# A change to a kernel

A Trainium2 kernel in raw Bass for eight cores. Each change is traced through the code before it is run; then its result is given, and at the end why.

## The reference

~~~python
import math
import jax, jax.numpy as jnp
from jax import lax
import numpy as np
D_MODEL = 2048
BATCH = 4
SEQ = 4096
DEPTH = 1
N_DIFF_HEADS = 6
HEAD_DIM = 128
V_HEAD_DIM = 2 * HEAD_DIM
ATTN_QK_WIDTH = N_DIFF_HEADS * 2 * HEAD_DIM
ATTN_V_WIDTH = N_DIFF_HEADS * V_HEAD_DIM
LAYER_INDEX = 1
LAMBDA_INIT = 0.8 - 0.6 * math.exp(-0.3 * (LAYER_INDEX - 1))
Q_BLOCK = 128
ROPE_THETA = 500000.0
ROT_DIM = HEAD_DIM // 4
N_FOURIER_GROUPS = 4
FOURIER_GROUP_DIM = 128
FOURIER_WIDTH = N_FOURIER_GROUPS * FOURIER_GROUP_DIM
Q_END = ATTN_QK_WIDTH
K_END = Q_END + ATTN_QK_WIDTH
V_END = K_END + ATTN_V_WIDTH
F_END = V_END + FOURIER_WIDTH
GA_END = F_END + D_MODEL
GF_END = GA_END + D_MODEL
IN_WIDTH = GF_END
D_FF = ((8 * D_MODEL // 3 + 255) // 256) * 256
RMS_EPS = 1e-5
kernel_name = "gated_diffattn_fnet_hybrid_block"
def rmsnorm(x, g):
    xf = x.astype(jnp.float32)
    y = xf * lax.rsqrt(jnp.mean(xf * xf, axis=-1, keepdims=True) + RMS_EPS)
    return (y * g.astype(jnp.float32)).astype(x.dtype)
def rope_tables(seq_len, dtype):
    pos = jnp.arange(seq_len, dtype=jnp.float32)
    inv_freq = ROPE_THETA ** (-jnp.arange(0, ROT_DIM, 2, dtype=jnp.float32) / ROT_DIM)
    ang = pos[:, None] * inv_freq[None, :]
    cos = jnp.cos(ang)[None, :, None, None, :].astype(dtype)
    sin = jnp.sin(ang)[None, :, None, None, :].astype(dtype)
    return cos, sin
def partial_rope(x, cos, sin):
    xr, xp = x[..., :ROT_DIM], x[..., ROT_DIM:]
    x1, x2 = xr[..., : ROT_DIM // 2], xr[..., ROT_DIM // 2:]
    rot = jnp.concatenate([x1 * cos - x2 * sin, x2 * cos + x1 * sin], axis=-1)
    return jnp.concatenate([rot, xp], axis=-1)
def diff_attention(q, k, v, lam):
    b, s = q.shape[0], q.shape[1]
    n_blk = s // Q_BLOCK
    scale = 1.0 / math.sqrt(HEAD_DIM)
    qb = jnp.moveaxis(q.reshape(b, n_blk, Q_BLOCK, N_DIFF_HEADS, 2, HEAD_DIM), 1, 0)
    def one_block(qblk):
        sc = jnp.einsum('bqhcd,bkhcd->bhcqk', qblk, k).astype(jnp.float32) * scale
        p = jax.nn.softmax(sc, axis=-1)
        a = (p[:, :, 0] - lam * p[:, :, 1]).astype(v.dtype)
        return jnp.einsum('bhqk,bkhe->bqhe', a, v)
    o = lax.map(one_block, qb)
    return jnp.moveaxis(o, 0, 1).reshape(b, s, N_DIFF_HEADS, V_HEAD_DIM)
def fourier_mix(f):
    ff = jnp.fft.fft2(f.astype(jnp.float32), axes=(1, 3), norm="ortho")
    return jnp.real(ff).astype(f.dtype)
def setup_inputs(seed: int = 0) -> dict:
    key = jax.random.key(seed)
    ks = jax.random.split(key, 16)
    f32 = jnp.float32
    def dense(k, fan_in, fan_out):
        return jax.random.normal(k, (fan_in, fan_out), f32) * fan_in ** -0.5
    return {
        "x": jax.random.normal(ks[0], (BATCH, SEQ, D_MODEL), f32),
        "g_mix": 1.0 + 0.02 * jax.random.normal(ks[1], (D_MODEL,), f32),
        "w_in": dense(ks[2], D_MODEL, IN_WIDTH),
        "lambda_q1": 0.1 * jax.random.normal(ks[3], (HEAD_DIM,), f32),
        "lambda_k1": 0.1 * jax.random.normal(ks[4], (HEAD_DIM,), f32),
        "lambda_q2": 0.1 * jax.random.normal(ks[5], (HEAD_DIM,), f32),
        "lambda_k2": 0.1 * jax.random.normal(ks[6], (HEAD_DIM,), f32),
        "g_subln": 1.0 + 0.02 * jax.random.normal(ks[7], (V_HEAD_DIM,), f32),
        "w_attn_branch": dense(ks[8], ATTN_V_WIDTH, D_MODEL),
        "w_four_branch": dense(ks[9], FOURIER_WIDTH, D_MODEL),
        "w_out": dense(ks[10], D_MODEL, D_MODEL),
        "g_ffn": 1.0 + 0.02 * jax.random.normal(ks[11], (D_MODEL,), f32),
        "w_gate": dense(ks[12], D_MODEL, D_FF),
        "w_up": dense(ks[13], D_MODEL, D_FF),
        "w_down": dense(ks[14], D_FF, D_MODEL),
        "g_final": 1.0 + 0.02 * jax.random.normal(ks[15], (D_MODEL,), f32),
    }
def reference(x, g_mix, w_in, lambda_q1, lambda_k1, lambda_q2, lambda_k2, g_subln,
              w_attn_branch, w_four_branch, w_out, g_ffn, w_gate, w_up, w_down, g_final):
    b, s, _ = x.shape
    cos, sin = rope_tables(s, x.dtype)
    lam = (jnp.exp(jnp.sum(lambda_q1.astype(jnp.float32) * lambda_k1.astype(jnp.float32)))
           - jnp.exp(jnp.sum(lambda_q2.astype(jnp.float32) * lambda_k2.astype(jnp.float32)))
           + LAMBDA_INIT)
    for _ in range(DEPTH):
        h = rmsnorm(x, g_mix)
        z = h @ w_in
        q = z[..., :Q_END].reshape(b, s, N_DIFF_HEADS, 2, HEAD_DIM)
        k = z[..., Q_END:K_END].reshape(b, s, N_DIFF_HEADS, 2, HEAD_DIM)
        v = z[..., K_END:V_END].reshape(b, s, N_DIFF_HEADS, V_HEAD_DIM)
        f = z[..., V_END:F_END].reshape(b, s, N_FOURIER_GROUPS, FOURIER_GROUP_DIM)
        gate_a = jax.nn.sigmoid(z[..., F_END:GA_END])
        gate_f = jax.nn.sigmoid(z[..., GA_END:GF_END])
        q = partial_rope(q, cos, sin)
        k = partial_rope(k, cos, sin)
        o = diff_attention(q, k, v, lam)
        o = rmsnorm(o, g_subln) * (1.0 - LAMBDA_INIT)
        branch_a = o.reshape(b, s, ATTN_V_WIDTH) @ w_attn_branch
        fm = fourier_mix(f).reshape(b, s, FOURIER_WIDTH)
        branch_f = fm @ w_four_branch
        merged = gate_a * branch_a + gate_f * branch_f
        x = x + merged @ w_out
        h2 = rmsnorm(x, g_ffn)
        x = x + (jax.nn.silu(h2 @ w_gate) * (h2 @ w_up)) @ w_down
    return rmsnorm(x, g_final)
~~~

## The kernel

This version passes the check below. Parts that the changes do not touch are left out, as marked.

~~~python
import contextlib
import math
import numpy as np
import ml_dtypes
import concourse.bass as bass
import concourse.mybir as mybir
from concourse.bass_utils import run_bass_kernel_spmd
F32 = mybir.dt.float32
BF16 = mybir.dt.bfloat16
AF = mybir.ActivationFunctionType
ALU = mybir.AluOpType
AX = mybir.AxisListType
D = 2048
S_FULL = 4096
T_OWN = 2048
NH = 6
# ... lines 17 to 35 left out
        key = ('dma', op.sem) if op.is_dma else op.eng
# ... lines 37 to 41 left out
class Sched:
# ... lines 43 to 65 left out
    def _add_wait(self, op, d, kind, force=False):
        w = self.waited[op.eng]
        if d.is_dma:
            key = ('dma', d.sem)
# ... lines 70 to 73 left out
            op.waits.append((key, val, None))
        else:
# ... lines 76 to 83 left out
            op.waits.append((key, None, d))
    def _deps(self, op, reads, writes):
# ... lines 86 to 102 left out
        for d, kind in deps:
            if d is op or (kind == 'waw' and op.is_dma and d.is_dma and op.sem == d.sem):
# ... lines 105 to 114 left out
    def op(self, eng, fn, reads=(), writes=()):
        o = self._new(eng, fn, False, None)
        self._deps(o, reads, writes)
        return o
    def dma(self, eng, fn, reads=(), writes=(), sem=None):
        self.dma_cnt[sem] = self.dma_cnt.get(sem, 0) + 1
        o = self._new(eng, fn, True, sem)
        o.dval = self.dma_cnt[sem]
        self._deps(o, reads, writes)
        return o
# ... lines 125 to 140 left out
    def emit(self):
# ... lines 142 to 148 left out
        with contextlib.ExitStack() as st:
# ... lines 150 to 167 left out
            def _(eng):
                run('pe', eng)
            @block.scalar
            def _(eng):
                run('act', eng)
            @block.vector
            def _(eng):
                run('dve', eng)
            @block.gpsimd
            def _(eng):
                run('pool', eng)
            @block.sync
            def _(eng):
                run('sp', eng)
def build_nc(dbg=False, stop_after=None):
    nc = bass.Bass("TRN2", target_bir_lowering=False)
    S = Sched(nc)
    def din(name, shape):
        return nc.dram_tensor(name, shape, F32, kind="ExternalInput").ap()
    def dscr(name, shape, dt):
        kind = "ExternalOutput" if (dbg and name in dbg) else "Internal"
        return nc.dram_tensor(name, shape, dt, kind=kind).ap()
    xT = din("xT", [16, 128, S_FULL])
    w_z = din("w_z", [68, 128, 16, 128])
# ... lines 192 to 197 left out
    sgn = din("sgn", [128, 1])
# ... lines 199 to 202 left out
    rope_c = din("rope_c", [128, S_FULL])
    rope_s = din("rope_s", [128, S_FULL])
    dft_c = nc.dram_tensor("dft_c", [T_OWN, 1024], BF16, kind="ExternalInput").ap()
    dft_s = nc.dram_tensor("dft_s", [T_OWN, 1024], BF16, kind="ExternalInput").ap()
    dft_cd = din("dft_cd", [128, 4, 128])
    out = nc.dram_tensor("out", [16, 128, T_OWN], F32, kind="ExternalOutput").ap()
    q_scr = dscr("q_scr", [12, 128, T_OWN], BF16)
# ... lines 210 to 215 stand in the diff
    yT_scr = dscr("yT_scr", [4, 128, 4, 512], BF16)
    x2_scr = dscr("x2_scr", [16, 4, 128, 512], F32)
    x3_scr = dscr("x3_scr", [16, 2, 128, 512], F32)
# ... lines 219 to 225 stand in the diff
        S.op('pe', lambda e: e.transpose(out=o, in_=i, identity=idn), reads, writes)
    def act(o, i, func, reads, writes, scale=1.0, bias=None, accum=None):
        kw = {}
        if bias is not None:
            kw['bias'] = bias
        if accum is not None:
            kw['accum_out'] = accum
        S.op('act', lambda e: e.activation(out=o, in_=i, func=func, scale=scale, **kw), reads, writes)
    def tt(eng, o, a, b, op, reads, writes):
        S.op(eng, lambda e: e.tensor_tensor(out=o, in0=a, in1=b, op=op), reads, writes)
    def ts(eng, o, a, s1, s2, op0, op1, reads, writes):
        if s2 is None:
            S.op(eng, lambda e: e.tensor_scalar(out=o, in0=a, scalar1=s1, scalar2=None, op0=op0), reads, writes)
        else:
            S.op(eng, lambda e: e.tensor_scalar(out=o, in0=a, scalar1=s1, scalar2=s2, op0=op0, op1=op1), reads, writes)
    def stt(eng, o, a, s, b, op0, op1, reads, writes):
        S.op(eng, lambda e: e.scalar_tensor_tensor(out=o, in0=a, scalar=s, in1=b, op0=op0, op1=op1), reads, writes)
    def cp(eng, o, i, reads, writes):
        if eng == 'act':
            S.op('act', lambda e: e.copy(out=o, in_=i), reads, writes)
        else:
            S.op(eng, lambda e: e.tensor_copy(out=o, in_=i), reads, writes)
    def recip(o, i, reads, writes):
        S.op('dve', lambda e: e.reciprocal(out=o, in_=i), reads, writes)
    def dma(q, o, i, reads, writes, sem):
        S.dma(q, lambda e: e.dma_start(out=o, in_=i), reads, writes, sem)
    def bcast_rows(ap_row, n):
        return bass.AP(ap_row.tensor, ap_row.offset, [[0, 128], [1, n]])
    def load_kblock(q, tile3, src3, k_tot, t0, tn, reads, writes, sem, ksplit=4):
        for k0 in range(0, k_tot, ksplit):
            k1 = min(k_tot, k0 + ksplit)
            dma(q, tile3[:, k0:k1, :], src3[k0:k1, :, t0:t0 + tn].rearrange("k p t -> p k t"), reads, writes, sem)
    def store_kblock(q, dst3, tile3, k_tot, t0, tn, reads, writes, sem, ksplit=4):
        for k0 in range(0, k_tot, ksplit):
            k1 = min(k_tot, k0 + ksplit)
            dma(q, dst3[k0:k1, :, t0:t0 + tn].rearrange("k p t -> p k t"), tile3[:, k0:k1, :], reads, writes, sem)
    def load_blk(q, tile3, scr4, blk, k_tot, reads, writes, sem, ksplit=8):
        for k0 in range(0, k_tot, ksplit):
            k1 = min(k_tot, k0 + ksplit)
            dma(q, tile3[:, k0:k1, :], scr4[blk, :, k0:k1, :], reads, writes, sem)
    def store_blk(q, scr4, tile3, blk, k_tot, reads, writes, sem, ksplit=8):
        for k0 in range(0, k_tot, ksplit):
            k1 = min(k_tot, k0 + ksplit)
            dma(q, scr4[blk, :, k0:k1, :], tile3[:, k0:k1, :], reads, writes, sem)
    def load_w(tile3, w2, r0, k_tot, c0, cn, writes, sem, ksplit=4):
        for k0 in range(0, k_tot, ksplit):
            k1 = min(k_tot, k0 + ksplit)
            dma('pool', tile3[:, k0:k1, :],
                w2[r0 + k0 * 128:r0 + k1 * 128, c0:c0 + cn].rearrange("(k p) n -> p k n", p=128), [], writes, sem)
    es = contextlib.ExitStack()
    def sb(name, shape, dt):
        return es.enter_context(nc.sbuf_tensor(name, shape, dt))
    def ps(name, shape, dt=F32):
        return es.enter_context(nc.psum_tensor(name, shape, dt))
    phase_tiles = []
    def T(name="t"):
        t = S.tile(name)
        phase_tiles.append(t)
        return t
    def Ts(n, name="t"):
        return [T(name) for _ in range(n)]
    def end_phase():
        nonlocal es
        S.barrier(phase_tiles)
# ... lines 290 to 297 left out
    if not stop('A'):
        hopf = [sb(f"b_h{i}", [128, 8, 2, 1024], F32) for i in range(2)]
        hop = [b[:].rearrange("p k a n -> p (k a n)").bitcast(BF16).rearrange("p (k c n) -> p k c n", k=8, c=8) for b in hopf]
        t_hop = [[Ts(8) for _ in range(8)] for _ in range(2)]
# ... lines 302 to 306 left out
        sqb = [sb(f"b_sq{i}", [128, 512], F32) for i in range(3)]; t_sqb = Ts(3)
        rpb = sb("b_rp", [128, 2, 1024], F32); t_rp = T()
        acc = sb("b_a", [128, 1024], F32); ta = Ts(2)
        gm = sb("b_gm", [128, 16], F32); sg = sb("b_sg", [128, 1], F32); onesb = sb("b_on", [128, 128], F32); epb = sb("b_ep", [128, 1], F32); t_c = T()
        pz = [ps(f"b_pz{i}", [128, 512]) for i in range(8)]; t_pz = Ts(8)
        cnt = {'wr': 0, 'wc': 0, 'out': 0, 'tm': 0, 'sq': 0, 'ws': 0, 'pz': 0}
        def rget(key, bufs, tiles):
            j = cnt[key] % len(bufs)
            cnt[key] += 1
            return bufs[j], tiles[j], f"b_{key}{j}"
        dma('sp', gm[:], g_mix, [], [t_c], 'b_g')
# ... lines 318 to 342 stand in the diff
                bw += [(w_f[0], w_f[1]), (w_f[2], w_f[3])]
            else:
                prev = [x for x in plan[:i] if x[0] == 'u']
                if not prev or prev[-1][2] != m:
                    bw += [(w_z[m[0]], w_z[m[1]])]
        bws = {'i': 0, 'u': 0}
        bslot = {}
        def bw_issue(n=1):
            for _ in range(n):
# ... lines 352 to 356 left out
                for q_ in range(2):
                    dst = b[:, 2 * q_:2 * q_ + 2, :, :].rearrange("p a k n -> p (a k n)")
# ... lines 359 to 361 left out
        def bw_next():
            i = bws['u']
            bws['u'] += 1
            return bslot.pop(i)
# ... lines 366 to 368 left out
            return pz[j], t_pz[j]
        def form_gen(P, hold=()):
            Hf, H, th = hopf[P % 2], hop[P % 2], t_hop[P % 2]
            nx = [0]
            def x_issue(upto, rd=()):
                while nx[0] < min(upto, 16):
                    i = nx[0]
# ... lines 376 to 386 stand in the diff
                    if i == 0:
                        act(acc[:, sl], src, AF.Square, tsrc, [ta[j]])
                    else:
                        b, t, _ = rget('sq', sqb, t_sqb)
                        act(b[:], src, AF.Square, tsrc, [t])
                        if prev is not None:
                            tt('dve', *prev)
                        prev = (acc[:, sl], acc[:, sl], b[:], ALU.add, [t, ta[j]], [ta[j]])
                    yield
            tt('dve', *prev)
            yield
            for j in range(2):
                PR, tpr = pzget()
                S.op('pe', lambda e, PR=PR, j=j: e.matmul(PR[:], lhsT=onesb[:], rhs=acc[:, j * 512:(j + 1) * 512], start=True, stop=True), [t_c, ta[j]], [tpr])
                act(acc[:, j * 512:(j + 1) * 512], PR[:], AF.Ln, [tpr, t_c], [ta[j]], scale=1.0 / D, bias=epb[:, 0:1])
                act(acc[:, j * 512:(j + 1) * 512], acc[:, j * 512:(j + 1) * 512], AF.Exp, [ta[j]], [ta[j]], scale=-0.5)
            yield
            ts('dve', acc[:, 512:1024], acc[:, 512:1024], sg[:, 0:1], None, ALU.mult, None, [ta[1], t_c], [ta[1]])
            for k in range(8):
                t_ = th[k]
                for a in range(2):
                    gk = gm[:, k + 8 * a:k + 8 * a + 1]
                    dst = H[:, k, 4 * a:4 * a + 2, :].rearrange("p c n -> p (c n)")
                    stt('dve', dst, Hf[:, k, a, :], gk, acc[:], ALU.mult, ALU.mult, t_[4 * a:4 * a + 4] + [t_c] + ta, t_[4 * a:4 * a + 4])
                yield
# ... lines 412 to 419 stand in the diff
            if what == 1:
                b, t, _ = rget('ws', wsb, t_ws)
                tt('dve', b[:].rearrange("p k n -> p (k n)"), V[:, 0, :], V[:, 3, :], ALU.add, [tw], [t])
                return {1: (b[:], t)}
            b, t, _ = rget('wc', wcb, t_wc)
            o = b[:].rearrange("p q k n -> p q (k n)")
            if what == 5:
                tt('dve', o, V[:, 0:3:2, :], V[:, 1:4:2, :], ALU.add, [tw], [t])
                return {5: (b[:, 0], t), 2: (b[:, 1], t)}
            tt('dve', o, V[:, 1:3, :], V[:, 3::-3, :], ALU.subtract, [tw], [t])
            return {7: (b[:, 0], t), 6: (b[:, 1], t)}
        def rope(src, tsrc, P, j, dst, tdst):
            pc, tpc, _ = rget('tm', tmb, t_tm)
            px, tpx, _ = rget('tm', tmb, t_tm)
            sl = slice(j * 512, (j + 1) * 512)
# ... lines 435 to 438 left out
        def dest(m, P):
            c0 = P * 1024
# ... lines 441 to 452 left out
        bg = {'g': None, 'rate': 0.0, 'acc': 0.0}
        def step(all_=False):
            bg['acc'] += bg['rate']
            while bg['g'] is not None and (all_ or bg['acc'] >= 1.0):
                bg['acc'] -= 1.0
                try:
                    next(bg['g'])
                except StopIteration:
                    bg['g'] = None
                    bg['acc'] = 0.0
# ... lines 463 to 469 stand in the diff
        for i_, _ in enumerate(form_gen(0)):
            if i_ in (16, 24):
                bw_issue(1)
        units = [i for i, x in enumerate(plan) if x[0] == 'u']
        cur = None
        comb = {}
        rp_cur = [None]
# ... lines 477 to 481 left out
        for i, (kd, P, m) in enumerate(plan):
            H = hop[P % 2]
            th = t_hop[P % 2]
            if kd == 'f':
# ... lines 486 to 488 left out
                for tp_ in range(2):
                    O, tO, so = rget('out', outb, t_out)
                    for q in range(2):
                        sl = slice((tp_ * 2 + q) * 128, (tp_ * 2 + q + 1) * 128)
# ... lines 493 to 505 left out
            ops = {3: (cur[0][:, 0], cur[1]), 4: (cur[0][:, 3], cur[1]), **comb}
            hidx = {2: 0, 5: 5, 1: 3, 3: 7, 4: 4, 6: 2, 7: 6}
            nu = [x for x in units if x > i]
            nxt = None
            fresh = False
            if nu:
                fresh = plan[nu[0]][2] != m
# ... lines 513 to 527 stand in the diff
                rope_load(P)
            B1, B2, B3, B4 = [pzget() for _ in range(4)]
            def prod(n, bk, first):
                Wn, twn = ops[n]
                Pb, tp = bk
                c = hidx[n]
                for k in range(8):
                    mm(Pb[:], Wn[:, k, :], H[:, k, c, :], first and k == 0, k == 7, [twn, th[k][c]], [tp], True)
            X, tX, _ = rget('tm', tmb, t_tm)
            Y, tY, _ = rget('tm', tmb, t_tm)
# ... lines 538 to 583 left out
            for O, tO, so, mi in ((O1, tO1, so1, m[0]), (O2, tO2, so2, m[1])):
                _, dst, td = dest(mi, P)
                late.append(lambda O=O, tO=tO, so=so, dst=dst, td=td: store(O, tO, so, dst, td))
            if nu:
                _, Pn, mn = plan[nu[0]]
                if mn[0] < 24 and mn[0] % 12 < 6 and rp_cur[0] != Pn:
                    rope_load(Pn)
            if nu and fresh:
                bw_issue(1)
                if nxt:
                    cur, comb = nxt, ncomb
                else:
                    cur = None
        for f_ in late:
# ... lines 598 to 631 stand in the diff
        S.op('dve', lambda e: e.reduce_sum(out=lam_s[:, 1:2], in_=lam_w[:, 1, :], axis=AX.X), [t_lam], [t_lam])
        act(lam_s[:, 2:4], lam_s[:, 0:2], AF.Exp, [t_lam], [t_lam])
        tt('dve', lam_s[:, 4:5], lam_s[:, 3:4], lam_s[:, 2:3], ALU.subtract, [t_lam], [t_lam])
        ts('dve', lam_s[:, 5:6], lam_s[:, 4:5], -LAMBDA_INIT, None, ALU.add, None, [t_lam], [t_lam])
        ts('dve', gss[:], gsb[:], 1.0 - LAMBDA_INIT, None, ALU.mult, None, [t_gs], [t_gs])
        neg_lam = lam_s[:, 5:6]
        scale = 1.0 / math.sqrt(128.0)
        csteps = [(h, qb) for h in range(NH) for qb in range(4)]
        def rows_of(i):
            r = [(2 * (i // 4), (i % 4) * 16, 0, 16), (2 * (i // 4), 64 + (i % 4) * 16, 16, 16)]
            a = i * 96
            done_ = 0
            while done_ < 96:
                z, o = (a + done_) // 128, (a + done_) % 128
                n = min(128 - o, 96 - done_)
# ... lines 647 to 756 stand in the diff
        tab = [[sb(f"d_t{i}{w}", [128, 16, 512], BF16) for w in range(2)] for i in range(2)]; t_tab = [Ts(2) for _ in range(2)]
        cdb = sb("d_cd", [128, 4, 128], BF16); cdf = sb("d_cdf", [128, 4, 128], F32); t_cd = T()
        xs_ = [sb(f"d_x{i}", [128, 4, 512], BF16) for i in range(2)]; t_xs_ = Ts(2)
        a2 = [sb(f"d_a{i}", [128, 2, 512], F32) for i in range(2)]; t_a2 = [Ts(2) for _ in range(2)]
        yst = [sb(f"d_y{i}", [128, 2, 512], BF16) for i in range(2)]; t_y = Ts(2)
        pab = [ps(f"d_pab{i}", [128, 512]) for i in range(6)]; t_pab = Ts(6)
        py = [ps(f"d_py{i}", [128, 512]) for i in range(2)]; t_py = Ts(2)
        for c0 in range(0, 16, 8):
            dma('sp', fsb[:, c0:c0 + 8, :], f_scr[c0 * 128:(c0 + 8) * 128, :].rearrange("(c p) n -> p c n", p=128), d_f, [t_f], 'd_f')
        dma('sp', cdf[:], dft_cd, [], [t_cd], 'd_cd')
# ... lines 767 to 774 left out
        for rb in range(2):
            for g in range(4):
                X = xs_[gi % 2]; tX = t_xs_[gi % 2]
                for w in range(2):
                    PP = []
                    for hf in range(2):
                        P = pab[bi % 6]; tp = t_pab[bi % 6]; bi += 1
# ... lines 782 to 799 left out
    K1 = 1024
    BASE = 16512
    def at(name, off, shape, dt):
        return nc.alloc_sbuf_tensor_at(name, shape, dt, offset=BASE + off)
    def rt(name, off, size):
        return S.region(name, off, off + size)
    class Ring:
        def __init__(self, name, off, n, shape, dt, step):
            self.name = name; self.n = n; self.off = off; self.step = step
            self.buf = [at(f"{name}{i}", off + i * step, shape, dt) for i in range(n)]
            self.t = [rt(f"{name}{i}", off + i * step, step) for i in range(n)]
            self.i = 0
        def get(self):
            j = self.i % self.n
            self.i += 1
            return self.buf[j], self.t[j], f"{self.name}{j}"
# ... lines 816 to 822 left out
    CST = 212832 - 1024 - 8 * K1
    g_ffn_s = at("k_gffn", CST, [128, 16], F32)
    g_fin_s = at("k_gfin", CST + 64, [128, 16], F32)
    eps_s = at("k_eps", CST + 128, [128, 1], F32)
    ones_f = at("k_ones", CST + 256, [128, 128], F32)
    t_cst = rt("k_cst", CST, 1024)
    Rb = at("k_R", CST + 1024, [128, 4, 512], F32)
    t_R = [rt("k_R", CST + 1024 + i * 2048, 2048) for i in range(4)]
    dma('sp', g_ffn_s[:], g_ffn, [], [t_cst], 'k_cst')
    dma('sp', g_fin_s[:], g_final, [], [t_cst], 'k_cst')
# ... lines 833 to 839 stand in the diff
    for p in range(2):
        for dc in range(16):
            wq.append((w_o[dc], 16))
    for p in range(2):
        for ff in range(44):
            wq.append((w_gu[ff][:, 0:16, :], 16))
            wq.append((w_gu[ff][:, 16:32, :], 16))
        for dc in range(16):
            wq.append((w_dn[dc][:, 0:16, :], 16))
            wq.append((w_dn[dc][:, 16:32, :], 16))
# ... lines 850 to 865 left out
    for _ in range(6):
        w_issue()
    on_all = at("e_on", 0, [128, 4, 12, 512], BF16)
    y_all = at("e_y", 48 * K1, [128, 4, 4, 512], BF16)
    t_on_ = [rt("e_on", i * 12 * K1, 12 * K1) for i in range(4)]
    t_y_ = [rt("e_y", 48 * K1 + i * 4 * K1, 4 * K1) for i in range(4)]
    mT = at("e_m", 64 * K1, [128, 4, 16, 512], BF16)
    t_mT = [[rt("e_m", 64 * K1 + (tb * 16 + k) * K1, K1) for k in range(16)] for tb in range(4)]
    gring = Ring("eg", 128 * K1, 2, [128, 2, 4, 512], BF16, 8 * K1)
    xring = Ring("ex", 144 * K1, 4, [128, 512], F32, 2 * K1)
# ... lines 876 to 883 stand in the diff
        dma('sp', on_all[:, tb, :, :], oT_scr[tb], [d_oT[tb]], [t_on_[tb]], f"e_on{tb}")
        dma('sp', y_all[:, tb, :, :], yT_scr[tb], [d_yT[tb]], [t_y_[tb]], f"e_y{tb}")
    for dc in range(16):
        W, tw = w_next()
        G, tg = g_cur
        if dc + 1 < 16:
            g_cur = load_gates(dc + 1)
        for tb in range(4):
            PA, tpa = bank()
            PF, tpf = bank()
            for k in range(12):
                mm(PA[:], W[:, k, :], on_all[:, tb, k, :], k == 0, k == 11, [tw, t_on_[tb]], [tpa])
            for k in range(4):
                mm(PF[:], W[:, 12 + k, :], y_all[:, tb, k, :], k == 0, k == 3, [tw, t_y_[tb]], [tpf])
            M1, t1, _ = te.get()
            M2, t2, _ = te.get()
            tt('dve', M1[:], PA[:], G[:, 0, tb, :], ALU.mult, [tpa, tg], [t1])
# ... lines 901 to 906 stand in the diff
    def make_R(tb, pb):
        P, tp = pb
        S.op('pe', lambda e: e.matmul(P[:], lhsT=ones_f[:], rhs=Rb[:, tb, :], start=True, stop=True), [t_cst, t_R[tb]], [tp])
    def fin_R(tb, pb):
        P, tp = pb
        act(Rb[:, tb, :], P[:], AF.Ln, [tp, t_cst], [t_R[tb]], scale=1.0 / D, bias=eps_s[:, 0:1])
        act(Rb[:, tb, :], Rb[:, tb, :], AF.Exp, [t_R[tb]], [t_R[tb]], scale=-0.5)
    def ssq_acc(tb, xv, tx, first, ring):
        if first:
            act(Rb[:, tb, :], xv, AF.Square, [tx], [t_R[tb]])
        else:
            q, tq, _ = ring.get()
# ... lines 919 to 932 left out
    def h_form(p, k):
        th = h_state['t']
        tmpb, t_tb, _ = tmp.get()
# ... lines 936 to 939 left out
        for (kk, j, dst, td) in ((k, 0, B11, th[0][k]), (k + 8, 1, B22, th[1][k]), (k, 1, B12, t_tb), (k + 8, 0, B21, t_tb)):
# ... lines 941 to 957 left out
    for i, (p, dc, j) in enumerate(seq):
# ... lines 959 to 963 left out
        X, tx = xl.pop((p, dc, j))
        P, tp = bank()
# ... lines 966 to 971 left out
        if j == 1:
            w_issue()
            if p == 1:
                if dc == 1:
                    for q in range(2):
                        pb = bank()
# ... lines 978 to 985 left out
    for q in range(2, 4):
        pb = bank()
        make_R(q, pb)
        fin_R(q, pb)
    aT = at("g_a", 64 * K1, [128, 44, 1024], BF16)
    x3T = at("h_x3", 0, [128, 16, 1024], F32)
    fin_q = []
    def fin_one(dc, j):
        v, tv, sv = tmp.get()
# ... lines 995 to 1000 left out
    def combine(g, u, lst):
# ... lines 1002 to 1006 left out
        for n in lst:
            x, y, op, rd = spec[n]
            b, t, _ = wcr.get()
# ... lines 1010 to 1012 left out
    for hf in range(2):
# ... lines 1014 to 1018 left out
        for ff in range(44):
# ... lines 1020 to 1023 left out
            def prod(n, bk, first, last):
                Wn, twn = ops[n]
                P, tp = bk
# ... lines 1027 to 1031 left out
            X, tX, _ = gr.get()
            Y, tY, _ = gr.get()
            Z, tZ, _ = tmp.get()
# ... lines 1035 to 1068 left out
        for dc in range(16):
            ws = [w_next() for _ in range(3)]
            x2b = []
            for j in range(2):
                v, tv, sv = tmp.get()
# ... lines 1074 to 1077 left out
            for j in range(2):
                P, tp = bank()
# ... lines 1080 to 1082 left out
                v, tv = x2b[j]
# ... lines 1084 to 1095 left out
        for j in range(2):
            pb = bank()
# ... lines 1098 to 1102 left out
        for dc in range(16):
# ... lines 1104 to 1189 left out
~~~

## The check

Each version is built for the chip and then run in the instruction-level simulator with its race detector on. The run must end, and the outputs must be finite and agree with the reference within bounds. A version can fail by a data race, a semaphore race, a deadlock, NaN or inf, wrong values, a read of memory that it has not written, or a refusal by the build. The simulator fills memory that was never written with NaN and refuses most reads of bytes that still belong to an earlier tile.

## Change 1, to the kernel above

~~~diff
--- before.py
+++ after.py
@@ -210,6 +210,8 @@
     k_scr = dscr("k_scr", [12, 128, S_FULL], BF16)
     vT_scr = dscr("vT_scr", [12, 128, S_FULL], BF16)
     f_scr = dscr("f_scr", [T_OWN, F_W], BF16)
+    hT_scr = dscr("hT_scr", [2, 128, 16, 512], BF16)
+    z_scr = dscr("z_scr", [32, 2, 128, 512], F32)
     ga_scr = dscr("ga_scr", [4, 128, 16, 512], BF16)
     gf_scr = dscr("gf_scr", [4, 128, 16, 512], BF16)
     oT_scr = dscr("oT_scr", [4, 128, 12, 512], BF16)
@@ -219,7 +221,7 @@
     def dtiles(n):
         return S.tiles(n, "dr")
     d_qT = dtiles(2); d_kT = dtiles(4); d_v = dtiles(4); d_f = dtiles(4)
-    d_ga = dtiles(4); d_gf = dtiles(4); d_oT = dtiles(4); d_yT = dtiles(4)
+    d_hT = dtiles(2); d_z = dtiles(2); d_ga = dtiles(4); d_gf = dtiles(4); d_oT = dtiles(4); d_yT = dtiles(4)
     def mm(o, l, r, st, sp, reads, writes, cont=False):
         S.op('pe', lambda e: e.matmul(o, lhsT=l, rhs=r, start=st, stop=sp, skip_group_check=cont), reads, writes)
     def tr(o, i, idn, reads, writes):
@@ -318,25 +320,27 @@
         dma('sp', sg[:], sgn, [], [t_c], 'b_g')
         S.op('dve', lambda e: e.memset(onesb[:], 1.0), [], [t_c])
         S.op('dve', lambda e: e.memset(epb[:], EPS), [], [t_c])
-        NA = 15
         own = list(range(12))
         for i in range(6):
             own += [12 + 2 * i, 13 + 2 * i]
         own_m = [(2 * i, 2 * i + 1) for i in range(34)]
-        oth_m = [(2 * i, 2 * i + 1) for i in range(6, 18)]
-        def schedule(P0, ms, a, b):
-            n = len(ms)
-            seq_ = [('u', P0, m) for m in ms[:a]]
-            seq_.insert(1, ('f', P0, None))
-            a_ = [('u', P0 + 1, m) for m in ms[:a]]
-            a_.insert(1, ('f', P0 + 1, None))
-            seq_ += a_
-            for m in ms[a:n - b]:
-                seq_ += [('u', P0, m), ('u', P0 + 1, m)]
-            seq_ += [('u', P0, m) for m in ms[n - b:]]
-            seq_ += [('u', P0 + 1, m) for m in ms[n - b:]]
-            return seq_
-        plan = schedule(0, own_m, NA, NA) + schedule(2, oth_m, 12, 0)
+        gates_m = own_m[18:]
+        oth_m = [(2 * i, 2 * i + 1) for i in list(range(12, 18)) + list(range(9, 12)) + list(range(6, 9))]
+        sh_m = own_m[12:16]
+        tail_m = own_m[16:18] + own_m[9:12] + own_m[3:6] + own_m[0:3] + own_m[6:9]
+        plan = [('u', 0, m) for m in gates_m]
+        plan.insert(1, ('f', 0, None))
+        for m in sh_m:
+            plan += [('u', 0, m), ('u', 1, m)]
+        plan.append(('f', 1, None))
+        plan += [('u', 0, m) for m in tail_m]
+        plan += [('u', 1, m) for m in tail_m[::-1]]
+        for P_ in (2, 3):
+            plan += [('u', P_, m) for m in oth_m]
+            plan.append(('f', P_, None))
+        first_of = {}
+        for x in plan:
+            first_of.setdefault(x[1], x)
         bw = []
         for i, (kd, P, m) in enumerate(plan):
             if kd == 'f':
@@ -376,11 +380,13 @@
                     k, a = i % 8, i // 8
                     dma('sp', Hf[:, k, a, :], xT[i, :, P * 1024:(P + 1) * 1024], list(rd), th[k][4 * a:4 * a + 4], f'b_x{P % 2}_{i}')
                     nx[0] += 1
-            x_issue(7, hold)
+            la = 7 if P == 0 else 4
+            x_issue(la, hold)
             prev = None
+            pend = []
             for i in range(16):
                 k, a = i % 8, i // 8
-                x_issue(i + 8)
+                x_issue(i + la + 1)
                 for j in range(2):
                     sl = slice(j * 512, (j + 1) * 512)
                     src, tsrc = Hf[:, k, a, sl], th[k][4 * a + 2 * j:4 * a + 2 * j + 2]
@@ -412,8 +418,20 @@
                 Hk = H[:, k, :, :]
                 tt('dve', Hk[:, 3, :], Hk[:, 0, :], Hk[:, 5, :], ALU.add, [t_[0], t_[5]], [t_[3]])
                 tt('dve', Hk[:, 2:7:4, :], Hk[:, 0:6:5, :], Hk[:, 1:5:3, :], ALU.add, [t_[0], t_[1], t_[4], t_[5]], [t_[2], t_[6]])
-                tt('dve', Hk[:, 7:3:-3, :], Hk[:, 1:5:3, :], Hk[:, 5::-5, :], ALU.subtract, [t_[0], t_[1], t_[4], t_[5]], [t_[7], t_[4]])
+                def last(Hk=Hk, t_=t_):
+                    tt('dve', Hk[:, 7:3:-3, :], Hk[:, 1:5:3, :], Hk[:, 5::-5, :], ALU.subtract, [t_[0], t_[1], t_[4], t_[5]], [t_[7], t_[4]])
+                if P == 1:
+                    for a in range(2):
+                        dma('sp', hT_scr[:, :, k + 8 * a, :].rearrange("t p n -> p t n"), Hk[:, 4 * a:4 * a + 2, :], t_[4 * a:4 * a + 2], d_hT, f'b_hs{k % 2}')
+                    pend.append(last)
+                    if len(pend) > 2:
+                        pend.pop(0)()
+                else:
+                    last()
                 yield
+            for f_ in pend:
+                f_()
+            yield
         def combine_b(w, what):
             W, tw = w
             V = W[:].rearrange("p q k n -> p q (k n)")
@@ -463,7 +481,7 @@
         def start_form(P, n, hold=()):
             step(True)
             bg['g'] = form_gen(P, hold)
-            bg['rate'] = 51.0 / (4 * n - 3)
+            bg['rate'] = 52.0 / (4 * n - 3)
             bg['acc'] = 1.0
             step()
         bw_issue(1)
@@ -513,15 +531,14 @@
                 if fresh and not any(plan[q][0] == 'f' for q in range(i, nu[0])):
                     nxt = bw_next()
             ncomb = {}
-            if P % 2 == 1 and m == (own_m if P == 1 else oth_m)[0]:
+            if (kd, P, m) == first_of[P]:
                 step(True)
-            if i == units[0]:
-                start_form(1, NA - 1, (t_hop[0][7][4],))
-            elif P == 1 and m == own_m[-NA]:
-                start_form(2, NA)
-            elif P == 2 and m == oth_m[0]:
-                step(True)
-                start_form(3, 12)
+                if P == 0:
+                    start_form(1, 15, (t_hop[0][7][4],))
+                elif P == 2:
+                    start_form(3, 12)
+            if P == 1 and m == tail_m[-1]:
+                start_form(2, 13)
             kinds = (dest(m[0], P)[0], dest(m[1], P)[0])
             is_rope = kinds[0] in ('q', 'k') and (m[0] % 12) < 6
             if is_rope and rp_cur[0] != P:
@@ -598,34 +615,41 @@
             f_()
         end_phase()
     if not stop('A') and not stop('B'):
-        kT = [sb(f"c_k{i}", [128, 2, S_FULL], BF16) for i in range(2)]; t_k = Ts(2)
-        vh = [sb(f"c_v{i}", [128, 32, 256], BF16) for i in range(2)]; t_v = Ts(2)
+        kT = [sb(f"c_k{i}", [128, 2, S_FULL], BF16) for i in range(2)]; t_k = [Ts(2) for _ in range(2)]
+        vb = sb("c_v", [128, 32, 256], BF16); t_v = Ts(4)
         qh = [sb(f"c_q{i}", [128, 2, 512], BF16) for i in range(2)]; t_q = Ts(2)
+        p1b = [sb(f"c_p1{i}", [128, S_FULL], BF16) for i in range(3)]; t_p1 = [Ts(2) for _ in range(3)]
+        p2b = [sb(f"c_p2{i}", [128, S_FULL], BF16) for i in range(2)]; t_p2 = [Ts(2) for _ in range(2)]
+        aT = [sb(f"c_a{i}", [128, 32, 512], BF16) for i in range(2)]; t_aT = [[Ts(4) for _ in range(2)] for _ in range(2)]
+        hg = sb("c_h", [128, 16, 512], BF16); t_hg = T()
+        wg = [sb(f"c_w{i}", [128, 16, 128], BF16) for i in range(3)]; t_wg = Ts(3)
+        zo = [sb(f"c_z{i}", [128, 512], F32) for i in range(3)]; t_zo = Ts(3)
+        lac = [sb(f"c_l{i}", [128, 2, 4], F32) for i in range(2)]; t_lac = Ts(2)
+        rl = [sb(f"c_r{i}", [128, 4], F32) for i in range(2)]; t_rl = Ts(2)
         ones = sb("c_ones", [128, 128], BF16); t_ones = T()
-        pT4 = sb("c_p4", [128, 8, 512], BF16); t_p = Ts(8)
-        gs2 = [sb(f"c_gs2{i}", [128, 2, 512], BF16) for i in range(2)]; t_gs2 = Ts(2)
-        gs1 = [sb(f"c_gs1{i}", [128, 512], BF16) for i in range(2)]; t_gs1 = Ts(2)
         lam_in = sb("c_lam", [128, 4, 128], F32); t_lam = T()
         lam_w = sb("c_lamw", [128, 2, 128], F32)
         lam_s = sb("c_lams", [128, 8], F32)
         gsb = sb("c_gs", [128, 2], F32); gss = sb("c_gss", [128, 2], F32); t_gs = T()
         epsb = sb("c_eps", [128, 1], F32)
-        rr = sb("c_rr", [128, 512], F32); t_rr = T()
-        oa = sb("c_oa", [128, 2, 512], F32); t_oa = T()
-        ob = sb("c_ob", [128, 2, 512], F32); t_ob = T()
         oo = sb("c_oo", [128, 2, 512], F32); t_oo = T()
         sq = sb("c_sq", [128, 2, 512], BF16); t_sq = T()
         rstd = sb("c_rstd", [128, 512], F32); t_rstd = T()
-        ssb = sb("c_ssb", [128, 512], F32); t_ssb = T()
+        sgc = sb("c_sg", [128, 1], F32)
         on = [sb(f"c_on{i}", [128, 2, 512], BF16) for i in range(2)]; t_on = Ts(2)
-        psc = [ps(f"c_sc{i}", [128, 512]) for i in range(3)]; t_sc = Ts(3)
-        pacc = [[ps(f"c_acc{s}{j}", [128, 512]) for j in range(2)] for s in range(2)]
-        t_acc = [Ts(2) for _ in range(2)]
-        psm = ps("c_psm", [128, 512]); t_psm = T()
+        psc = [ps(f"c_sc{i}", [128, 1024]) for i in range(2)]; t_sc = Ts(2)
+        pacc = [ps(f"c_acc{j}", [128, 512]) for j in range(2)]; t_acc = Ts(2)
+        pg = [ps(f"c_pg{j}", [128, 512]) for j in range(2)]; t_pg = Ts(2)
+        pgi = [0]
+        def pgget():
+            j = pgi[0] % 2
+            pgi[0] += 1
+            return pg[j], t_pg[j]
         S.op('dve', lambda e: e.memset(ones[:], 1.0), [], [t_ones])
         S.op('dve', lambda e: e.memset(epsb[:], EPS), [], [t_gs])
         dma('sp', lam_in[:].rearrange("p a b -> p (a b)"), bass.AP(lams.tensor, 0, [[0, 128], [1, 512]]), [], [t_lam], 'c_lam')
         dma('sp', gsb[:], g_sub, [], [t_gs], 'c_gs')
+        dma('sp', sgc[:], sgn, [], [t_gs], 'c_gs')
         tt('dve', lam_w[:, 0, :], lam_in[:, 0, :], lam_in[:, 1, :], ALU.mult, [t_lam], [t_lam])
         tt('dve', lam_w[:, 1, :], lam_in[:, 2, :], lam_in[:, 3, :], ALU.mult, [t_lam], [t_lam])
         S.op('dve', lambda e: e.reduce_sum(out=lam_s[:, 0:1], in_=lam_w[:, 0, :], axis=AX.X), [t_lam], [t_lam])
@@ -647,110 +671,158 @@
                 r.append((2 * z + 1 if z < 3 else 6 + z - 3, o, 32 + done_, n))
                 done_ += n
             return r
-        def c_load_kv(h):
+        def c_load_k(h):
             b = h % 2
             for c in range(2):
                 for (m, o, p0, n) in rows_of(2 * h + c):
-                    dma('sp', kT[b][p0:p0 + n, c, :], k_scr[m, o:o + n, :], d_kT, [t_k[b]], f'c_k{b}')
-            for c0 in range(0, 32, 8):
-                S.dma('sp', lambda e, c0=c0: e.dma_start_transpose(out=vh[b][:, c0:c0 + 8, :], in_=vT_scr[2 * h:2 * h + 2, :, c0 * 128:(c0 + 8) * 128].rearrange("a p n -> (a p) n")),
-                      d_v, [t_v[b]], f'c_v{b}')
+                    dma('sp', kT[b][p0:p0 + n, c, :], k_scr[m, o:o + n, :], d_kT, [t_k[b][c]], f'b_x1_{4 + 2 * b + c}')
+        def c_load_v(h, j):
+            S.dma('sp', lambda e: e.dma_start_transpose(out=vb[:, 8 * j:8 * j + 8, :], in_=vT_scr[2 * h:2 * h + 2, :, j * 1024:(j + 1) * 1024].rearrange("a p n -> (a p) n")),
+                  d_v, [t_v[j]], f'b_x1_{j}')
         def c_load_q(si):
             h, qb = csteps[si]
             for c in range(2):
                 for (m, o, p0, n) in rows_of(2 * h + c):
                     dma('sp', qh[si % 2][p0:p0 + n, c, :], q_scr[m, o:o + n, qb * 512:(qb + 1) * 512], [d_qT[qb // 2]], [t_q[si % 2]], f'c_q{si % 2}')
-        c_load_kv(0)
-        c_load_q(0)
-        items = [(si, c, kc) for si in range(len(csteps)) for c in range(2) for kc in range(32)]
-        def rec_S(i):
-            si, c, kc = items[i]
+        NG = len(csteps) * 32
+        def rec_S(G):
+            si, r = G // 32, G % 32
+            qt, c, ch = r // 8, (r // 4) % 2, r % 4
+            h = csteps[si][0]
+            for n in range(2):
+                k0 = ch * 1024 + n * 512
+                mm(psc[G % 2][:, n * 512:(n + 1) * 512], qh[si % 2][:, c, qt * 128:(qt + 1) * 128], kT[h % 2][:, c, k0:k0 + 512], True, True,
+                   [t_k[h % 2][c], t_q[si % 2]], [t_sc[G % 2]])
+        def rec_exp(G):
+            it, r = G // 8, G % 8
+            c, ch = r // 4, r % 4
+            P, tp = (p1b[it % 3], t_p1[it % 3]) if c == 0 else (p2b[it % 2], t_p2[it % 2])
+            act(P[:, ch * 1024:(ch + 1) * 1024], psc[G % 2][:], AF.Exp, [t_sc[G % 2]], [tp[ch // 2], t_lac[it % 2]], scale=scale,
+                accum=lac[it % 2][:, c, ch:ch + 1])
+        def combine_p(it):
+            si, qt = it // 4, it % 4
+            assert si < 2 or si - 2 in pv_done
+            L, tL = lac[it % 2], t_lac[it % 2]
+            R, tR = rl[it % 2], t_rl[it % 2]
+            P1, tp1 = p1b[it % 3], t_p1[it % 3]
+            P2, tp2 = p2b[it % 2], t_p2[it % 2]
+            S.op('dve', lambda e: e.reduce_sum(out=R[:, 0:2], in_=L[:], axis=AX.X), [tL], [tR])
+            recip(R[:, 2:4], R[:, 0:2], [tR], [tR])
+            ts('dve', R[:, 3:4], R[:, 3:4], neg_lam, None, ALU.mult, None, [tR, t_lam], [tR])
+            for hf in range(2):
+                sl = slice(hf * 2048, (hf + 1) * 2048)
+                ts('dve', P2[:, sl], P2[:, sl], R[:, 3:4], None, ALU.mult, None, [tR, tp2[hf]], [tp2[hf]])
+                ts('dve', P1[:, sl], P1[:, sl], R[:, 2:3], None, ALU.mult, None, [tR, tp1[hf]], [tp1[hf]])
+                tt('dve', P1[:, sl], P1[:, sl], P2[:, sl], ALU.add, [tp1[hf], tp2[hf]], [tp1[hf]])
+                A, tA = aT[si % 2], t_aT[si % 2][hf][qt]
+                S.dma('sp', lambda e, A=A, P1=P1, sl=sl, hf=hf, qt=qt: e.dma_start_transpose(out=A[:, 16 * hf:16 * hf + 16, qt * 128:(qt + 1) * 128], in_=P1[:, sl]),
+                      [tp1[hf]], [tA], f'b_x0_{(si % 2) * 8 + qt * 2 + hf}')
+        def pv_gen(si):
             h, qb = csteps[si]
-            mm(psc[i % 3][:], kT[h % 2][:, c, kc * 128:(kc + 1) * 128], qh[si % 2][:, c, :], True, True,
-               [t_k[h % 2], t_q[si % 2]], [t_sc[i % 3]])
-        def epi1a(si):
+            A, tA = aT[si % 2], t_aT[si % 2]
+            for kc in range(32):
+                for j in range(2):
+                    mm(pacc[j][:], vb[:, kc, j * 128:(j + 1) * 128], A[:, kc, :], kc == 0, kc == 31, [t_v[kc // 8]] + tA[kc // 16], [t_acc[j]])
+                    yield 1
+                if qb == 3 and h + 1 < NH and kc % 8 == 7:
+                    c_load_v(h + 1, kc // 8)
+            pv_done.add(si)
             for j in range(2):
-                stt('dve', oo[:, j, :], ob[:, j, :], neg_lam, oa[:, j, :], ALU.mult, ALU.add, [t_ob, t_oa, t_lam], [t_oo])
-        def epi1b(si):
-            act(sq[:].rearrange("p a b -> p (a b)"), oo[:].rearrange("p a b -> p (a b)"), AF.Square, [t_oo], [t_sq])
-        def epi2a(si, pb, tpb):
+                cp('dve', oo[:, j, :], pacc[j][:], [t_acc[j]], [t_oo])
+            tt('dve', sq[:].rearrange("p a b -> p (a b)"), oo[:].rearrange("p a b -> p (a b)"), oo[:].rearrange("p a b -> p (a b)"), ALU.mult, [t_oo], [t_sq])
+            epi.append([si, 6])
+        epi = []
+        pv_done = set()
+        def epilogue(si):
+            h, qb = csteps[si]
+            PB, tpb = pgget()
             for j in range(2):
-                mm(pb[:], ones[:], sq[:, j, :], j == 0, j == 1, [t_ones, t_sq], [tpb])
-            cp('dve', ssb[:], pb[:], [tpb], [t_ssb])
-        def epi2b(si):
-            act(rstd[:], ssb[:], AF.Ln, [t_ssb, t_gs], [t_rstd], scale=1.0 / 256.0, bias=epsb[:, 0:1])
+                mm(PB[:], ones[:], sq[:, j, :], j == 0, j == 1, [t_ones, t_sq], [tpb])
+            act(rstd[:], PB[:], AF.Ln, [tpb, t_gs], [t_rstd], scale=1.0 / 256.0, bias=epsb[:, 0:1])
             act(rstd[:], rstd[:], AF.Exp, [t_rstd], [t_rstd], scale=-0.5)
-        def epi2c(si):
-            h, qb = csteps[si]
             ON = on[si % 2]; ton = t_on[si % 2]
             for j in range(2):
                 stt('dve', ON[:, j, :], oo[:, j, :], gss[:, j:j + 1], rstd[:], ALU.mult, ALU.mult, [t_oo, t_gs, t_rstd], [ton])
             dma('sp', oT_scr[qb, :, 2 * h:2 * h + 2, :], ON[:], [ton], [d_oT[qb]], f'c_st{si % 2}')
-        def evac_a(si, c):
-            act(rr[:], psm[:], AF.Ln, [t_psm], [t_rr])
-            act(rr[:], rr[:], AF.Exp, [t_rr], [t_rr], scale=-1.0)
-        def evac_b(si, c):
-            dst = oa if c == 0 else ob
-            tdst = t_oa if c == 0 else t_ob
-            for j in range(2):
-                tt('dve', dst[:, j, :], pacc[c][j][:], rr[:], ALU.mult, [t_acc[c][j], t_rr], [tdst])
+        gl = [(b, m) for b in range(2) for m in range(32)]
+        gst = {'w': 0}
+        def gw_issue():
+            i = gst['w']
+            if i < len(gl):
+                gst['w'] += 1
+                dma('pool', wg[i % 3][:], w_z[36 + gl[i][1]], [], [t_wg[i % 3]], f'b_wr{i % 3}')
+        def hg_load(b):
+            dma('sp', hg[:], hT_scr[b], d_hT, [t_hg], 'c_h')
+        def gate_gen():
+            for i, (b, m) in enumerate(gl):
+                PG, tpg = pgget()
+                for k in range(16):
+                    mm(PG[:], wg[i % 3][:, k, :], hg[:, k, :], k == 0, k == 15, [t_wg[i % 3], t_hg], [tpg])
+                    if k < 15:
+                        yield
+                gw_issue()
+                Z, tZ = zo[i % 3], t_zo[i % 3]
+                if b == 0:
+                    cp('dve', Z[:], PG[:], [tpg], [tZ])
+                else:
+                    ts('dve', Z[:], PG[:], sgc[:, 0:1], None, ALU.mult, None, [tpg, t_gs], [tZ])
+                dma('sp', z_scr[m, b], Z[:], [tZ], [d_z[b]], f'b_x1_{8 + i % 3}')
+                if m == 31 and b == 0:
+                    hg_load(1)
+                    for _ in range(20):
+                        yield 1
+                yield
+        c_load_k(0)
+        c_load_q(0)
+        hg_load(0)
+        for j in range(4):
+            c_load_v(0, j)
+        for _ in range(3):
+            gw_issue()
+        gates = gate_gen()
+        pvq = []
+        gacc = 0.0
+        pacc_ = 0.0
+        LAG = 12
         rec_S(0)
-        rec_S(1)
-        n_items = len(items)
-        pending_evac = None
-        pending_ones = None
-        for i, (si, c, kc) in enumerate(items):
+        for G in range(NG):
+            si, r = G // 32, G % 32
             h, qb = csteps[si]
-            if i + 2 < n_items:
-                rec_S(i + 2)
-            slot = i % 8
-            PT = pT4[:, slot, :]; tpp = t_p[slot]
-            V = vh[h % 2]; tv = t_v[h % 2]
-            ACC = pacc[c]; tacc = t_acc[c]
-            act(PT, psc[i % 3][:], AF.Exp, [t_sc[i % 3]], [tpp], scale=scale)
-            mm(ACC[0][:], V[:, kc, 0:128], PT, kc == 0, kc == 31, [tv, tpp], [tacc[0]])
-            mm(ACC[1][:], V[:, kc, 128:256], PT, kc == 0, kc == 31, [tv, tpp], [tacc[1]])
-            if c == 0 and kc == 0:
-                if qb == 0 and h + 1 < NH:
-                    c_load_kv(h + 1)
+            if G + 1 < NG:
+                rec_S(G + 1)
+            rec_exp(G)
+            if r == 1:
+                if qb == 1 and h + 1 < NH:
+                    c_load_k(h + 1)
                 if si + 1 < len(csteps):
                     c_load_q(si + 1)
-            if kc % 4 == 1 and pending_ones is not None:
-                pending_ones(); pending_ones = None
-            if kc == 4 and pending_evac is not None:
-                evac_a(*pending_evac)
-            if kc == 6 and pending_evac is not None:
-                evac_b(*pending_evac); pending_evac = None
-            if kc % 4 == 3:
-                base = slot - 3
-                gp = (kc // 4) % 2
-                tgrp = [t_p[base + u] for u in range(4)]
-                tt('dve', gs2[gp][:], pT4[:, base:base + 2, :], pT4[:, base + 2:base + 4, :], ALU.add, tgrp, [t_gs2[gp]])
-                tt('dve', gs1[gp][:], gs2[gp][:, 0, :], gs2[gp][:, 1, :], ALU.add, [t_gs2[gp]], [t_gs1[gp]])
-                def ones_mm(gp=gp, kc=kc):
-                    mm(psm[:], ones[:], gs1[gp][:], kc == 3, kc == 31, [t_ones, t_gs1[gp]], [t_psm])
-                pending_ones = ones_mm
-            if kc == 31:
-                pending_evac = (si, c)
-            if si > 0 and c == 0:
-                if kc == 9:
-                    epi1a(si - 1)
-                elif kc == 14:
-                    epi1b(si - 1)
-                elif kc == 20:
-                    epi2a(si - 1, psc[i % 3], t_sc[i % 3])
-                elif kc == 26:
-                    epi2b(si - 1)
-                elif kc == 30:
-                    epi2c(si - 1)
-        pending_ones()
-        evac_a(*pending_evac)
-        evac_b(*pending_evac)
-        epi1a(len(csteps) - 1)
-        epi1b(len(csteps) - 1)
-        epi2a(len(csteps) - 1, psc[0], t_sc[0])
-        epi2b(len(csteps) - 1)
-        epi2c(len(csteps) - 1)
+            if r % 8 == 7:
+                combine_p(G // 8)
+            if r == LAG and si > 0:
+                pvq.append(pv_gen(si - 1))
+            pacc_ += 2.5 if pvq else 0.0
+            gacc += 3.36 - (2.5 if pvq else 0.0)
+            while pvq and pacc_ >= 1.0:
+                pacc_ -= 1.0
+                if next(pvq[0], None) is None:
+                    pvq.pop(0)
+                    pacc_ = 0.0
+            while gacc >= 1.0:
+                gacc -= 1.0
+                next(gates, None)
+            for e_ in list(epi):
+                e_[1] -= 1
+                if e_[1] <= 0:
+                    epilogue(e_[0])
+                    epi.remove(e_)
+        for _ in gates:
+            pass
+        for g_ in pvq + [pv_gen(len(csteps) - 1)]:
+            for _ in g_:
+                pass
+            for e_ in epi:
+                epilogue(e_[0])
+            epi.clear()
         end_phase()
     if not stop('A') and not stop('B') and not stop('C'):
         fsb = sb("d_f", [128, 16, 512], BF16); t_f = T()
@@ -833,7 +905,8 @@
     S.op('dve', lambda e: e.memset(ones_f[:], 1.0), [], [t_cst])
     S.op('dve', lambda e: e.memset(eps_s[:], EPS), [], [t_cst])
     wring = Ring("wr", 152 * K1, 6, [128, 16, 128], BF16, 4 * K1)
-    tmp = Ring("tm", 190 * K1, 4, [128, 512], F32, 2 * K1)
+    zt = at("ez", 190 * K1, [128, 2, 2, 512], F32)
+    t_zt = [rt("ez", (190 + 4 * i) * K1, 4 * K1) for i in range(2)]
     wq = []
     for dc in range(16):
         wq.append((w_af[dc], 16))
@@ -876,8 +949,12 @@
     te = Ring("te", 176 * K1, 7, [128, 512], F32, 2 * K1)
     def load_gates(dc):
         b, t, s = gring.get()
-        dma('sp', b[:, 0, :, :], ga_scr[:, :, dc, :].rearrange("t p n -> p t n"), d_ga, [t], s)
-        dma('sp', b[:, 1, :, :], gf_scr[:, :, dc, :].rearrange("t p n -> p t n"), d_gf, [t], s)
+        dma('sp', b[:, 0, 0:2, :], ga_scr[0:2, :, dc, :].rearrange("t p n -> p t n"), d_ga, [t], s)
+        dma('sp', b[:, 1, 0:2, :], gf_scr[0:2, :, dc, :].rearrange("t p n -> p t n"), d_gf, [t], s)
+        for w in range(2):
+            dma('sp', zt[:, w, :, :], z_scr[16 * w + dc].rearrange("t p n -> p t n"), d_z, [t_zt[w]], f"ez{w}")
+        for w in range(2):
+            act(b[:, w, 2:4, :].rearrange("p t n -> p (t n)"), zt[:, w, :, :].rearrange("p t n -> p (t n)"), AF.Sigmoid, [t_zt[w]], [t])
         return b, t
     g_cur = load_gates(0)
     for tb in range(4):
@@ -901,6 +978,7 @@
             tt('dve', M2[:], PF[:], G[:, 1, tb, :], ALU.mult, [tpf, tg], [t2])
             tt('dve', mT[:, tb, dc, :], M1[:], M2[:], ALU.add, [t1, t2], [t_mT[tb][dc]])
         w_issue()
+    tmp = Ring("tm", 190 * K1, 4, [128, 512], F32, 2 * K1)
     d_x2t = [[S.tile("x2") for _ in range(4)] for _ in range(16)]
     d_x3t = [[S.tile("x3") for _ in range(2)] for _ in range(16)]
     d_outt = []
~~~

### Trace

1. Hunks in order.
 - hT_scr (bf16), z_scr (fp32), d_hT and d_z are added.
 - Phase B's plan is rebuilt: gates only for P=0, and the tail reversed for P=1.
 - form_gen: lookahead 7 or 4; for P=1, stores of H to hT_scr on `b_hs{k%2}` and a deferred `last`.
 - start_form rate and triggers change.
 - Phase C: query-major scores, row sums through `accum`, P combined on VectorE, DMA transpose into aT, PV lagging, gate matmuls for P=1 interleaved.
 - Phase E: zt at 190K, a Sigmoid on load, tmp ring built later.

2. Plan coverage. gates_m covers blocks 36..67 for P=0. sh_m (24..31) runs for P=0 and P=1. tail_m holds 2+3+3+3+3 = 14 pairs: 32..35, 18..23, 6..11, 0..5, 12..17. Every q, k and v block is therefore formed for P=0 and P=1. oth_m has 12 pairs, k and v for P=2,3. Each P has one 'f'. Weight sharing across the turn: u(0, tail_m[-1]) is followed by u(1, tail_m[-1]), and the list adds no weight because `prev[-1][2] != m` is false. `fresh` is false there too. The two agree.

3. Does the last 'f' of P=3 find its two weights issued? The prologue issues three and each fresh unit one more; the issuing lines inside 'f' are left out. If 'f' replaces what it uses, the last unit has its own weight and two more ahead, which are exactly the two pairs of w_f. No printed line contradicts that.

4. H buffers. Form 2 starts at the first P=1 tail unit, after all P=0 units. Form 3 starts at the first P=2 unit, after all P=1 units and ('f',1). `x_issue` writes th tiles, so the remaining readers, the hT stores included, are waited for. first_of[1] is a unit, and `step(True)` finishes form 1 and its pending `last` calls before it.

5. Rope at the turn. u(0, own_m[8]) is a rope unit followed directly by a rope unit of P=1, and `rope_load(Pn)` is recorded at its end. Would a deferred rope of P=0 read the new table? The printed `late` entries are stores only. Lines 538 to 583 are left out, so whether rope calls also go there is not visible. This remains a residual risk.

6. `b_hs{k%2}`. At trip k=2 both stores of k=2 are recorded on b_hs0, then `last` of k=0 runs, waiting on b_hs0 for the second store of k=0 (it writes t_[4], which that store reads). Can increments of k=2 fill that count? The Trainium skill (DMA page) warns of exactly this when two DMAs in flight share a semaphore. Each store also writes d_hT. The skipped case is only `kind == 'waw' ... op.sem == d.sem`; k=1 uses b_hs1, so the store of k=2 is held for k=1's, and k=1's for k=0's. Thus k=0 has landed before k=2 is issued. This holds if writers of d_hT are kept as dependencies, in lines not printed.

7. hT layout. c = 4a + t, so `hT_scr[:, :, k + 8 * a, :]` receives token halves t=0,1. `last` changes slots 7 and 4 only, and slot 4 is protected by the WAR. The second half carries sg, and gate block b=1 is multiplied by sgc. Weight operands follow Strassen with raw quadrants: V0+V3, H0+H5 and so on. A direct 16-step product of w_z with hT therefore gives the same z, provided sgn is ±1 and uniform across partitions.

8. Phase C space, in bytes: kT 32768, vb 16384, qh 4096, p1b 24576, p2b 16384, aT 65536, hg 16384, wg 12288, zo 6144, oo 4096, sq 2048, rstd 2048, on 4096, lam_in 2048, lam_w 1024, ones 256. The sum is 210176; small tensors add about 150 before padding. The top used by phase E is BASE+212832, so about 212.8 kB is available. It fits with about 2.5 kB spare. PSUM: psc 2×2 banks, pacc 2, pg 2, total 8. Each score matmul fills one bank.

9. Score pipeline. G=0: rec_S(0), rec_S(1), exp(0). G=1: rec_S(2) into psc[0] is held until exp(0). G=767: no further S. qh[(si+1)%2] is loaded at r=1, after all of si-1's scores were recorded; kT[(h+1)%2] at qb=1 after head h-1. lac columns c,ch get eight sums per it, reduced `[128,2,4]` to two. R[2]=1/l1, R[3]=-lam/l2, so P1 becomes p1 - lam·p2.

10. The assert `si - 2 in pv_done`. PV of si-1 starts at r=12 and needs 65 nexts at 2.5 per G: 26 trips, ending at r=37, that is r=5 of the next step. combine_p of that step first runs at r=7. The assert holds, with exact binary steps. At si=23 PV(22) has 50 of 65 nexts; the drain finishes it, runs its epilogue, then PV(23).

11. Transpose. P1[:, sl] is [128 queries, 2048 keys]; A[:, 16hf.., qt*128..] gets key-within-chunk on partitions, chunk, query, matching vb[:, kc, ...] as the contraction. It is 2-byte, 128 partitions, destination SBUF. The Trainium skill lists crossbar transposes as HWDGE only; both v and P transposes go from 'sp', a single stream, so the two-stream corruption does not arise. The output is strided by 512 elements; the skill does not say that this is refused.

12. Semaphore reuse in phase C. b_x0_0..15 are indexed by (si%2, qt, hf); b_x1_0..3 serve v, 4..7 k, 8..10 zo; b_wr0..2 serve wg. Each is refilled only after readers of its slot, which waited for the previous load. For the stores of zo, the slot's WAR is the wait. One batch is in flight on each.

13. pg rotation. A gate holds one pg bank through 16 nexts. An epilogue takes the other; two epilogues within one gate would take the gate's bank. Epilogues are 32 G apart and bring about 42 gate nexts between them, so a gate never spans two. The 20 idle yields fall after the evacuation. hg_load(1) is recorded after gate 31's products. oo is rewritten 32 G later, while its epilogue follows at the sixth countdown, 5 G later.

14. Phase E. `te` ends at 176+14 = 190K; zt covers 190..198K; CST starts at 203616 bytes against 202752. ga_scr and gf_scr blocks 0:2 come from P=0, blocks 2:4 from z_scr rows 16w+dc, all 32 of which are written. zt[w] reload waits for the Sigmoid through t_zt. tmp uses the same bytes later through regions by address.

15. Deadlock: every wait targets an operation recorded earlier, and queues run in recorded order, so no cycle appears.

16. Weighing: no certain fault was found. The riskiest new access is the shared b_hs count, closed by the d_hT ordering through the other semaphore; the unseen rope deferral comes next. The expectation is a pass.

Verdict before the run: it passes the check (chance of passing: 70 in 100).

### Result

The version passed the check. It also gave the right result on a Trainium2 chip.

## Why change 1 passed

A near version gave wrong values:

~~~text
output 0 (4, 4096, 2048): relative error 1.153e-01 (under 2e-2 is asked for); farthest at (2, 1088, 830): 1.5536813735961914 for 0.30948492884635925
~~~

From that version to this one:

~~~diff
--- before.py
+++ after.py
@@ -702,4 +702,5 @@
         def combine_p(it):
             si, qt = it // 4, it % 4
+            assert si < 2 or si - 2 in pv_done
             L, tL = lac[it % 2], t_lac[it % 2]
             R, tR = rl[it % 2], t_rl[it % 2]
@@ -726,4 +727,5 @@
                 if qb == 3 and h + 1 < NH and kc % 8 == 7:
                     c_load_v(h + 1, kc // 8)
+            pv_done.add(si)
             for j in range(2):
                 cp('dve', oo[:, j, :], pacc[j][:], [t_acc[j]], [t_oo])
@@ -731,4 +733,5 @@
             epi.append([si, 6])
         epi = []
+        pv_done = set()
         def epilogue(si):
             h, qb = csteps[si]
@@ -818,6 +821,7 @@
             for _ in g_:
                 pass
-        for e_ in epi:
-            epilogue(e_[0])
+            for e_ in epi:
+                epilogue(e_[0])
+            epi.clear()
         end_phase()
     if not stop('A') and not stop('B') and not stop('C'):
~~~

The easiest place to break was the end of phase C. `oo` and `sq` exist once, and every `pv_gen` overwrites them after its last product, while the normalisation and store wait in `epi` for `epilogue(si)`.

Inside the loop, PV runs finish 32 G apart and each epilogue follows within the sixth countdown. At the end this spacing is gone. PV(22) starts at r=12 of the last step and gets 20 × 2.5 = 50 of its 65 `next` calls, so the drain holds PV(22) and PV(23) back to back. The passing version runs `for e_ in epi: epilogue(e_[0])` and `epi.clear()` inside `for g_ in pvq + [...]`, so `epilogue(22)` is recorded before PV(23) rewrites `oo`.

The near version ran the epilogues after both drains. `epilogue(22)` then normalised step 23's `oo`. Every access was tracked and ordered, hence finite wrong values and no race. `csteps[22]` is (5, 2), so `oT_scr[2]` is wrong for head 5: queries 1024 to 1535 of a core. The message's farthest token, 1088, lies there (the token split over cores is not printed, so likely).

The rule comes from the code: tile dependencies follow recorded order, so a buffer's consumer must be recorded before its next writer.

The trace in hindsight. The forecast was right. Step 10 decided it: "PV(22) has 50 of 65 nexts; the drain finishes it, runs its epilogue, then PV(23)" is exactly the order that the near version lacked. Step 13 covers the same buffer inside the loop.



Step 16 ranked the `b_hs` count as riskiest; the near version's fault lay instead at the place of step 10.

Step 3 (how 'f' replaces weights), step 5 (rope possibly deferred) and step 6 (dependencies on `d_hT`) rested on left-out lines, and step 7 on an assumed uniform ±1 `sgn`. The pass, with the right result on the chip, settles these for this schedule, as it does the strided transpose output of step 11.

To carry over. When generators are interleaved in a software pipeline and share a single output buffer, run the drain after the main loop by hand. Count how many generators are still open there, and check that each one's consumer is recorded before the next one writes the buffer.
